# A change to a kernel

A Trainium2 kernel in Tile for eight cores. Each change is traced through the code before it is run; then its result is given, and at the end why.

## The inputs

From the reference program:

~~~python
D_MODEL = 2048
BATCH = 1
SEQ = 512
DEPTH = 1
SGU_WIDTH = D_MODEL // 2
SGU_CHUNK = 128
SGU_GROUPS = 8
SGU_GROUP_DIM = SGU_WIDTH // SGU_GROUPS
HY_WIDTH = D_MODEL // 2
HY_ORDER = 2
HY_SHORT = 3
HY_EMB = 33
HY_BANDS = (HY_EMB - 1) // 2
HY_FILTER_HIDDEN = 64
HY_DIRS = 2
HY_DECAY_TARGET = 1e-2
HY_FAST_DECAY = 0.3
HY_SLOW_DECAY = 1.5
HY_FILTER_INIT_SCALE = 0.05
N_BRANCHES = 2
D_FF = 4 * D_MODEL
IN_WIDTH = 2 * SGU_WIDTH + (HY_ORDER + 1) * HY_WIDTH + N_BRANCHES * D_MODEL
N_MOD = 6
DEEPNORM_ALPHA = (2.0 * DEPTH) ** 0.25
DEEPNORM_BETA = (8.0 * DEPTH) ** -0.25
LN_EPS = 1e-5
kernel_name = "hybrid_gmlp_hyena_deepnorm_adaln_block"
~~~

The reference program's inputs, by name, type and shape, before any split over the cores:

~~~text
x: bfloat16 [1, 512, 2048]
c: bfloat16 [1, 2048]
w_ada: bfloat16 [1, 2048, 12288]
b_ada: bfloat16 [1, 12288]
w_in: bfloat16 [1, 2048, 9216]
b_in: bfloat16 [1, 9216]
sgu_ln_g: bfloat16 [1, 1024]
sgu_ln_b: bfloat16 [1, 1024]
sgu_w: bfloat16 [1, 8, 128, 128]
sgu_b: bfloat16 [1, 8, 128]
hy_conv_w: bfloat16 [1, 3, 3072]
hy_conv_b: bfloat16 [1, 3072]
hy_w1: bfloat16 [1, 33, 64]
hy_b1: bfloat16 [1, 64]
hy_w2: bfloat16 [1, 64, 64]
hy_b2: bfloat16 [1, 64]
hy_freq: bfloat16 [1, 64]
hy_w3: bfloat16 [1, 64, 4096]
hy_skip: bfloat16 [1, 2, 1024]
w_branch_a: bfloat16 [1, 1024, 2048]
w_branch_b: bfloat16 [1, 1024, 2048]
w_o: bfloat16 [1, 2048, 2048]
b_o: bfloat16 [1, 2048]
ln1_g: bfloat16 [1, 2048]
ln1_b: bfloat16 [1, 2048]
w_m1: bfloat16 [1, 2048, 8192]
b_m1: bfloat16 [1, 8192]
w_m2: bfloat16 [1, 8192, 2048]
b_m2: bfloat16 [1, 2048]
ln2_g: bfloat16 [1, 2048]
ln2_b: bfloat16 [1, 2048]
~~~

## The kernel

This version passes the check below. Parts that the changes do not touch are left out, as marked.

~~~python
import math
from contextlib import contextmanager
import ml_dtypes
import numpy as np
import concourse.bass as bass
import concourse.tile as tile
from concourse import mybir
BF = mybir.dt.bfloat16
F32 = mybir.dt.float32
ACT = mybir.ActivationFunctionType
ALU = mybir.AluOpType
AX = mybir.AxisListType
GROUPS = [list(range(8))]
AXES = ("core_a", "core_b", "hbm")
L = 512
ALPHA = 2.0 ** 0.25
EPS = 1e-5
MAGIC = 1.5 * 2.0 ** 23
def input_shard_spec():
    return {
        "x": (None, AXES, None),
        "c": (None, AXES),
# ... lines 23 to 39 left out
def _split3(a):
    a = a.astype(np.float32)
    hi = a.astype(ml_dtypes.bfloat16)
    r = a - hi.astype(np.float32)
    mid = r.astype(ml_dtypes.bfloat16)
    lo = (r - mid.astype(np.float32)).astype(ml_dtypes.bfloat16)
    return hi, mid, lo
def _tiles(m):
    return np.ascontiguousarray(m.reshape(-1, 128, m.shape[1]).transpose(1, 0, 2))
def _constants():
    bf = ml_dtypes.bfloat16
# ... lines 51 to 73 left out
    eye = np.eye(128, dtype=np.float32)
    return dict(fdft=fdft, idft=idft, kdft=kdft, feats=np.ascontiguousarray(feats), win=win, eye=eye.astype(bf))
def kernel(tc, ins, outs):
    nc = tc.nc
    class Ordered:
        def __init__(self, eng, names):
            self.eng, self.names = eng, names
        def __getattr__(self, n):
            f = getattr(self.eng, n)
            if n not in self.names:
                return f
            return lambda *a, **k: tc.keep_in_program_order(f(*a, **k))
    v = Ordered(nc.vector, ("tensor_copy", "tensor_tensor", "tensor_scalar", "scalar_tensor_tensor", "tensor_reduce",
                            "reciprocal", "memset"))
    s = Ordered(nc.scalar, ("activation", "copy", "dma_start"))
    pool = Ordered(nc.gpsimd, ("tensor_scalar", "tensor_tensor"))
    pe = Ordered(nc.tensor, ("matmul", "transpose"))
    K = {n: nc.inline_tensor(a, name="const_" + n) for n, a in _constants().items()}
    I = {n: a for n, a in ins.items()}
    out = outs[0]
    dma = Ordered(nc.sync, ("dma_start",)).dma_start
    with tc.sbuf_pool(name="sb", bufs=1) as sb, tc.psum_pool(name="ps", bufs=1) as pp:
        def T(shape, dt=F32, name=None, tag=None):
            return sb.tile(list(shape), dt, name=name, tag=tag or name)
        def acc(name):
            return pp.tile([128, 512], F32, name=name, tag="acc", bufs=3)
        def ch(name):
            return pp.tile([128, 512], F32, name=name, tag="ch", bufs=3)
        turn = [0]
        def any_acc(name):
            turn[0] += 1
            return (acc, ch)[turn[0] % 2](name)
        def sm(name, shape=(128, 512), dt=F32):
            return pp.tile(list(shape), dt, name=name, tag="sm", bufs=2)
        def pinned(ins):
            seen = nc.cur_bb.bb.instructions
            at = next(i for i in range(len(seen) - 1, -1, -1) if seen[i] is ins)
            prev = next((i for i in reversed(seen[:at]) if i.engine == ins.engine), None)
            if prev is not None:
                tc.add_manual_dep(ins, prev.name, mybir.DependencyInfo(mybir.DependencyClass.NoSync, mybir.DependencyReason.DATA),
                                  reason="program order")
        @contextmanager
        def block(outs_, n, name):
            with tc.collective(replica_groups=GROUPS, shared_outs=outs_, sems=n, stream=name) as cc:
                for sig in cc.barrier_signals:
                    pinned(sig)
                yield cc
        def send(cc, i, dst, src, sync, pat, form="repeat"):
            inc = cc.remote_dma_broadcast_einops(dst, src, remote_sem=cc.sems[i], **{form: pat})
            pinned(cc.last_trigger.ins)
            cc.wait_inc(cc.sems[i], inc, acquire=[sync])
        def xchg(dst, src, pat, name):
            with block([dst], 1, name) as cc:
                send(cc, 0, dst, src, cc.shared_outs[0], pat)
# ... lines 128 to 132 left out
        def load_wada1(i):
            dma(out=wada1[:, :, i * 1024:(i + 1) * 1024], in_=wav[:, :, i * 1024:(i + 1) * 1024])
# ... lines 135 to 163 left out
        KS = [2 * r + j for j in range(2) for r in range(8)]
        def load_win(k):
            dma(out=win[:, k], in_=w5[k * 128:(k + 1) * 128, 2:5, bass.ds(pid * 128, 128)])
        def load_gate(g, a, z):
            dma(out=wgt[:, g, a:z, :], in_=w4[:, g, a:z, bass.ds(pid * 256, 256)])
        def load_uv(g, a, z):
            dma(out=wuv[:, g, a:z, :], in_=wz[:, g, a:z, bass.ds(pid * 128, 128)])
# ... lines 171 to 178 left out
        XP = ((0, 1024), (1024, 2048), (2048, 4096), (4096, 6144), (6144, 8192))
        xall = [xz[:, a:z].rearrange("p (r f) -> p r f", r=8) for a, z in XP]
        def xk(k):
            q, o = (k // 2, k % 2) if k < 4 else (1 + k // 4, k % 4)
            return xall[q].rearrange("p r (k t) -> p k r t", t=64)[:, o]
        def xf(k):
            return ct[:, k * 512:(k + 1) * 512]
        wo = ct[:, 8192:12288].rearrange("p (k c) -> p k c", c=256)
        gt = ct[:, 12288:14336].rearrange("p (n a c) -> p n a c", n=4, c=128)
# ... lines 188 to 197 left out
        def warm(n):
            p = acc("warm")
            for _ in range(n):
                pe.matmul(p[:].rearrange("p (n c) -> p n c", n=4), ones[:], ones[:].unsqueeze(1).to_broadcast([128, 4, 128]), start=True, stop=True)
        def transpose_x(j):
            for k in range(8):
                pe.transpose(pxt[j][:, k * 64:(k + 1) * 64], xt[:, (8 * j + k) * 128:(8 * j + k + 1) * 128], eye[0:64, 0:64])
# ... lines 205 to 210 left out
        pc = pp.tile([128, 2], BF, name="pc", tag="ch", bufs=3)
        pe.transpose(pc[:, 0:2], crow[:], eye[0:2, 0:2])
        csil = T([128, 2], BF, "csil")
        s.activation(csil[:], pc[:, 0:2], ACT.Silu)
        transpose_x(0)
        v.tensor_copy(xto[:, 0, :], pxt[0][:])
        mods = T([128, 96], F32, "mods")
        fb = T([64, 3], F32, "fb")
        h1 = T([64, 512], F32, "h1", tag="q4")
        hl = T([64, 2, 512], BF, "hl", tag="q3")
        def sin_layer(p_in, b, nm, mid=None):
            y = T([64, 512], F32, "sy" + nm, tag=f"q{b}")
            v.tensor_scalar(y[:], p_in, fb[:, 2:3], fb[:, b:b + 1], ALU.mult, ALU.add)
            if mid:
                mid()
            n = T([64, 512], F32, "sn" + nm, tag="q2")
            v.tensor_scalar(n[:], y[:], MAGIC, MAGIC, ALU.add, ALU.subtract)
            v.tensor_tensor(y[:], y[:], n[:], ALU.subtract)
            return y
        def first_layer():
            pr0 = pp.tile([128, 4], BF, name="pr0", tag="ch", bufs=3)
            pe.transpose(pr0[0:64, 0:3], rowsf[:], eye[0:3, 0:3])
            col0 = T([64, 3], F32, "col0")
            v.tensor_copy(col0[:], pr0[0:64, 0:3])
            v.tensor_scalar(fb[:, 2:3], col0[:, 2:3], 1.0 / (2 * math.pi), None, ALU.mult)
            v.tensor_scalar(fb[:, 0:2], col0[:, 0:2], fb[:, 2:3], None, ALU.mult)
            p1 = acc("p1")
            for i in range(3):
                pe.matmul(p1[0:64, :], w1[:], feats[:, i, :], start=(i == 0), stop=(i == 2))
            return p1
        def first_sin(p1, mid):
            y1 = sin_layer(p1[0:64, :], 0, "1", mid)
            y1s.append(y1)
        y1s = []
        def second_layer():
            p2 = acc("p2")
            for i in range(2):
                pe.matmul(p2[0:64, :], w2r[:], hl[:, i, :], start=(i == 0), stop=(i == 1))
            return p2
        def modpart(lo, hi, wsl, nm, p=None, mid=None):
            n = hi - lo
            pm = p or any_acc("pm" + nm)
            for q in range(n):
                if mid and q == n // 2:
                    mid()
                for j in range(2):
                    pe.matmul(pm[:, q:q + 1], wsl(j, q), csil[:, j:j + 1], start=(j == 0), stop=(j == 1))
            part = T([128, n], F32, "mpart" + nm)
            s.copy(part[:], pm[:, 0:n])
            return part
        def modsum(al, lo, hi):
            v.tensor_reduce(mods[:, lo:hi], al.rearrange("p r f -> p f r"), AX.X, ALU.add)
            v.tensor_tensor(mods[:, lo:hi], mods[:, lo:hi], badc[:, lo:hi], ALU.add)
        pb = sm("pb", (128, 96), BF)
        badc = T([128, 96], F32, "badc")
        def bias():
            pe.transpose(pb[:], badar[:], eye[0:96, 0:96])
            v.tensor_copy(badc[:], pb[:])
            v.tensor_scalar(badc[:, 16:32], badc[:, 16:32], 1.0, None, ALU.add)
        def mpiece(h, nm, p=None, mid=None):
            return modpart(0, 16, lambda j, q: wada1[:, j, (q // 8 * 16 + 8 * h + q % 8) * 128:(q // 8 * 16 + 8 * h + q % 8 + 1) * 128], nm, p=p, mid=mid)
        mv = mods[:, 0:32].rearrange("p (s h k) -> p h s k", s=2, h=2)
        bav = badc[:, 0:32].rearrange("p (s h k) -> p h s k", s=2, h=2)
        def modsum1(h, al):
            v.tensor_reduce(mv[:, h], al[:].rearrange("p r (s k) -> p s k r", s=2), AX.X, ALU.add)
            v.tensor_tensor(mv[:, h], mv[:, h], bav[:, h], ALU.add)
        def modulate(k):
            v.tensor_scalar(xf(k).rearrange("p (r t) -> p r t", r=8), xk(k), mods[:, 16 + k:17 + k], mods[:, k:k + 1], ALU.mult, ALU.add)
# ... lines 279 to 305 left out
        def more(n=1):
            for _ in range(n):
                if small:
                    small.pop(0)()
# ... lines 310 to 352 left out
        dma(out=wbb, in_=I["w_branch_b"][0].rearrange("(k p) c -> p k c", p=128))
        wada2 = rt[:].rearrange("p (b j c) -> p b j c", b=4, j=2)
        wm1 = rt[:].rearrange("p (b k c) -> p b k c", b=4, k=16)
        l2r = T([128, 3, 256], BF, "l2r")
        def load_ada(a, z):
            for i in range(a, z):
                dma(out=wada2[:, i], in_=wav[:, :, 4096 + i * 2048:6144 + i * 2048])
        w3p = T([64, 2, 2, 128], BF, "w3p", tag="a3")
        def w3_sums():
            v.tensor_tensor(w3p[:, 0], w3[:, 0:2], w3[:, 2:4], ALU.add)
            v.tensor_tensor(w3p[:, 1], w3[:, 0:2], w3[:, 2:4], ALU.subtract)
        def filt(n):
            p = (acc if n == 2 else sm)(f"pg{n}")
            pe.matmul(p[:], h2f[:, n * 128:(n + 1) * 128], w3p[:].rearrange("h a b c -> h (a b c)"), start=True, stop=True)
            v.tensor_tensor(gt[:, n], p[:].rearrange("p (a c) -> p a c", c=128),
                            wind[:, n, :].unsqueeze(1).to_broadcast([128, 4, 128]), ALU.mult)
            if n == 0:
                v.scalar_tensor_tensor(gt[0:1, 0, 0:2, :], skr[:], 1.0 / 512.0, gt[0:1, 0, 0:2, :], ALU.mult, ALU.add)
        pacc = {g: ch(f"pin{g}") for g in (2, 3, 4)}
        pg0 = [acc(f"pgt0{j}") for j in range(2)]
        def inproj(k):
            for g in (2, 3, 4):
                pe.matmul(pacc[g][:], win[:, k, g - 2, :], xf(k), start=(k == 0), stop=(k == 15))
            for j in range(2):
                pe.matmul(pg0[j][:], wgt[:, 0, k, j * 128:(j + 1) * 128], xf(k), start=(k == 0), stop=(k == 15))
        def spectrum(kt):
            ps = [sm(f"psp{kt}{a}") for a in range(2)]
            for a in range(2):
                for ri in range(2):
                    for n in range(2):
                        pe.matmul(ps[a][:, ri * 256:(ri + 1) * 256], kdft[:, ri, a, n, kt * 128:(kt + 1) * 128],
                                  gt[:, 2 * a + n, 2 * ri:2 * ri + 2, :].rearrange("p a c -> p (a c)"), start=(n == 0), stop=(n == 1))
            se = T([128, 512], F32, f"se{kt}", tag="q3")
            s.copy(se[:], ps[0][:])
            for a, op in ((0, ALU.add), (1, ALU.subtract)):
                v.tensor_tensor(spec[:, kt + 2 * a].rearrange("p a b c -> p (a b c)"), se[:], ps[1][:], op)
        mal = [T([128, 8, 16], F32, f"mal1{h}") for h in range(2)]
        xown = T([128, 8, 2, 64], BF, "xown", tag="st1")
        with block([mal[0][:], mal[1][:]] + xall, 7, "in") as cc:
            send(cc, 1, xall[0], xto[:, 0, 0:128], xall[0], "R p f -> S p R f")
            send(cc, 0, mal[0][:], mpa[:], mal[0][:], "R p f -> S p R f")
            send(cc, 6, xall[1], xto[:, 0, 128:256], xall[1], "R p f -> S p R f")
            send(cc, 4, xall[2], xto[:, 0, 256:512], xall[2], "R p f -> S p R f")
            def first_tiles():
                modsum1(0, mal[0])
                modulate(0)
                modulate(1)
            first_tiles()
            first_sin(p1, None)
            s.activation(h1[:], y1s[0][:], ACT.Sin, scale=6.283185)
            s.copy(hl[:, 0, :], h1[:])
            for k in range(2, 8):
                modulate(k)
            v.tensor_tensor(hl[:, 1, :], h1[:], hl[:, 0, :], ALU.subtract)
            inproj(0)
            inproj(1)
            transpose_x(1)
            s.copy(xto[:, 1, 0:256], pxt[1][:, 0:256])
            inproj(2)
            inproj(3)
            p2 = second_layer()
            mpb1 = mpiece(1, "b1", sm("pmb1"))
            y2 = sin_layer(p2[0:64, :], 1, "2")
            h2f = T([64, 512], BF, "h2f", tag="a4")
            s.activation(h2f[:], y2[:], ACT.Sin, scale=6.283185)
            send(cc, 2, mal[1][:], mpb1[:], mal[1][:], "R p f -> S p R f")
            send(cc, 3, xall[3], xto[:, 1, 0:256], xall[3], "R p f -> S p R f")
            s.copy(xto[:, 1, 256:512], pxt[1][:, 256:512])
            send(cc, 5, xall[4], xto[:, 1, 256:512], xall[4], "R p f -> S p R f")
            for k in range(4, 8):
                inproj(k)
            modsum1(1, mal[1])
            for k in range(8, 12):
                modulate(k)
            w3_sums()
            for k in range(12, 16):
                modulate(k)
        load_ada(0, 2)
        wsT = T([128, 128], BF, "wsT")
        rsr = T([1, 128], F32, "rsr", tag="vsq")
        lbr = T([1, 128], F32, "lbr")
        cola = T([128, 21], F32, "cola")
        rb = T([128, 128], F32, "rb")
        def sgu_rows(i):
            if i == 0:
                pwt = sm("pwt", (128, 128), BF)
                pe.transpose(pwt[:], sgw[:], eye[:])
                s.copy(wsT[:], pwt[:])
            elif i == 1:
                prs = sm("prs")
                pe.matmul(prs[0:1, 0:128], ones[:, 0:1], wsT[:], start=True, stop=True)
                s.copy(rsr[:], prs[0:1, 0:128])
                s.copy(lbr[:], lbrb[:])
            elif i == 2:
                prb = sm("prb")
                pe.matmul(prb[:, 0:128], lbr[:], rsr[:], start=True, stop=False)
                pe.matmul(prb[:, 0:128], ones[0:1, :], sbrb[:], start=False, stop=True)
                s.copy(rb[:], prb[:, 0:128])
            else:
                pra = sm("pra", (128, 21), BF)
                pe.transpose(pra[:], rowsa[:], eye[0:21, 0:21])
                s.copy(cola[:], pra[:])
        for i in range(8, 16):
            inproj(i)
            if i == 9:
                filt(0)
                sgu_rows(0)
            if i == 10:
                filt(1)
                sgu_rows(1)
            if i == 11:
                filt(2)
                filt(3)
            if i == 12:
                spectrum(0)
            if i == 13:
                sgu_rows(2)
                sgu_rows(3)
            if i == 14:
                spectrum(1)
        zc = T([128, 3, 512], BF, "zc", tag="SZ")
        zps = [T([128, 514], F32, f"zp{g}", tag=f"z{g}") for g in range(3)]
        c0s = [T([128, 512], F32, f"cv{g}", tag=("q0", "q1", "q4")[g]) for g in range(3)]
        for g in range(3):
            v.memset(zps[g][:, 0:1], 0.0)
            v.memset(zps[g][:, 513:514], 0.0)
        def conv_a(g):
            s.activation(zps[g][:, 1:513], pacc[2 + g][:], ACT.Identity, bias=cola[:, 2 + g:3 + g])
            s.activation(c0s[g][:], zps[g][:, 0:512], ACT.Identity, bias=cola[:, 18 + g:19 + g], scale=cola[:, 9 + g:10 + g])
        def conv_v(g):
            zp, c0 = zps[g], c0s[g]
            v.scalar_tensor_tensor(c0[:], zp[:, 1:513], cola[:, 12 + g:13 + g], c0[:], ALU.mult, ALU.add)
            v.scalar_tensor_tensor(zc[:, g, :], zp[:, 2:514], cola[:, 15 + g:16 + g], c0[:], ALU.mult, ALU.add)
        ut = T([128, 4, 128], BF, "ut0", tag="b0")
        x1t = T([128, 4, 128], BF, "x1t", tag="b1")
        def fold(src):
            eo = T([128, 2, 256], BF, f"eo{src}", tag=("b2", "b3")[src])
            v.tensor_tensor(eo[:, 0, :], zc[:, src, 0:256], zc[:, src, 511:255:-1], ALU.add)
            v.tensor_tensor(eo[:, 1, :], zc[:, src, 0:256], zc[:, src, 511:255:-1], ALU.subtract)
            return eo
        def tok_major(src, dst, eo):
            p = sm(f"pzt{src}", (128, 512), BF)
            for n in range(4):
                pe.transpose(p[:, n * 128:(n + 1) * 128], eo[:, n // 2, n % 2 * 128:n % 2 * 128 + 128], eye[:])
            v.tensor_copy(dst[:].rearrange("p n c -> p (n c)"), p[:])
        gates = [[T([128, 512], BF, f"gate{g}{j}") for j in range(2)] for g in range(2)]
        pv = []
        def open_gate(g, j, p):
            s.activation(gates[g][j][:], p[:], ACT.Sigmoid, bias=cola[:, 5 + 2 * g + j:6 + 2 * g + j])
        def gate_steps():
            pv.append(acc("pv"))
            pe.matmul(pv[0][:].rearrange("p (n c) -> p n c", n=4), ones[0:1, :], vbr[:].unsqueeze(1).to_broadcast([1, 4, 128]),
                      start=True, stop=False, skip_group_check=True)
            for k in range(16):
                for n in range(4):
                    pe.matmul(pv[0][:, n * 128:(n + 1) * 128], xf(k)[:, n * 128:(n + 1) * 128], wuv[:, 1, k, :],
                              start=False, stop=(k == 15 and n == 3), skip_group_check=True)
                yield
            p = acc("pu")
            for k in range(16):
                pe.matmul(p[:], wuv[:, 0, k, :], xf(k), start=(k == 0), stop=(k == 15))
                if k == 15:
                    s.activation(uT[:], p[:], ACT.Gelu, bias=cola[:, 0:1])
                yield
            for j in range(2):
                p = acc(f"pgt1{j}")
                for k in range(16):
                    pe.matmul(p[:], wgt[:, 1, k, j * 128:(j + 1) * 128], xf(k), start=(k == 0), stop=(k == 15))
                    if k == 15:
                        open_gate(1, j, p)
                    yield
        steps = gate_steps()
        def fill(n):
            for _ in range(n):
                next(steps, None)
        conv_a(0)
        conv_v(0)
        eo = fold(0)
        open_gate(0, 0, pg0[0])
        conv_a(1)
        conv_a(2)
        open_gate(0, 1, pg0[1])
        uT = T([128, 512], BF, "uT", tag="a0")
        fill(13)
        tok_major(0, ut, eo)
        conv_v(1)
        eo = fold(1)
        fill(3)
        vg = T([128, 4, 128], F32, "vg", tag="q5")
        vst = T([128, 8], F32, "vst")
        vsq = T([128, 128], F32, "vsq")
        for n in range(4):
            s.activation(vg[:, n, :], pv[0][:, n * 128:(n + 1) * 128], ACT.Gelu, accum_out=vst[:, n:n + 1])
        for n in range(4):
            s.activation(vsq[:], vg[:, n, :], ACT.Square, accum_out=vst[:, 4 + n:5 + n])
        s.copy(wada2[0:1, 2:4, 0, 0:1], vst[0:1, 0:2].unsqueeze(2))
        load_ada(2, 4)
        vsa = T([128, 8, 8], F32, "vsa")
        with block([vsa[:], xown[:], yall[0], yall[1]], 4, "y") as cc:
            send(cc, 0, vsa[:], vst[:], vsa[:], "R p f -> S p R f")
            send(cc, 3, xown[:].rearrange("p r j t -> p r (j t)"),
                 xto[:].rearrange("p h (s q) -> p (h s) q", s=4), xown[:].rearrange("p r j t -> p r (j t)"),
                 "R p S f -> S p R f", "rearrange")
            yfs = [T([128, 4, 128], BF, f"yf{i}", tag=("b3", "a1")[i]) for i in range(2)]
            def forward(o, u):
                pf = [ch(f"pf{o}{i}") for i in range(2)]
                for i in range(2):
                    for kt in range(4):
                        for n in range(2):
                            pe.matmul(pf[i][:, kt * 128:(kt + 1) * 128], fdft[:, i, n, kt * 128:(kt + 1) * 128], u[:, 2 * i + n, :],
                                      start=(n == 0), stop=(n == 1))
                return pf
            def product(o, pf):
                uc = pf[0][:].rearrange("p (k c) -> p k c", c=128)
                us = pf[1][:].rearrange("p (k c) -> p k c", c=128)
                kr = spec[:, :, 0, o, :]
                ki = spec[:, :, 1, o, :]
                tmp = [T([128, 4, 128], BF, f"ct{i}", tag=f"q{i}") for i in range(4)]
                v.tensor_tensor(tmp[0][:], uc, kr, ALU.mult)
                v.tensor_tensor(tmp[3][:], uc, ki, ALU.mult)
                v.tensor_tensor(tmp[1][:], us, ki, ALU.mult)
                v.tensor_tensor(yfs[0][:], tmp[0][:], tmp[1][:], ALU.subtract)
                v.tensor_tensor(tmp[2][:], us, kr, ALU.mult)
                v.tensor_tensor(yfs[1][:], tmp[2][:], tmp[3][:], ALU.add)
            t2 = [T([128, 512], F32, f"cvt{i}", tag=f"z{i}") for i in range(2)]
            for i in range(2):
                pool.tensor_scalar(t2[i][:], zps[2][:, 1 + i:513 + i], cola[:, 14 + 3 * i:15 + 3 * i], None, ALU.mult)
                pool.tensor_tensor(zc[:, 2, :] if i else c0s[2][:], c0s[2][:], t2[i][:], ALU.add)
            pf = forward(0, ut)
            fill(3)
            tok_major(1, x1t, eo)
            product(0, pf)
            fill(13)
            pi = ch("pi0")
            for i in range(2):
                for n in range(2):
                    for kt in range(4):
                        c = (2 * i + n) * 128
                        pe.matmul(pi[:, c:c + 128], idft[:, i, kt, n * 128:(n + 1) * 128], yfs[i][:, kt, :], start=(kt == 0), stop=(kt == 3))
            ut1 = T([128, 4, 128], BF, "ut1", tag="b2")
            um = [T([128, 2, 256], BF, f"um{i}", tag=f"q{i}") for i in range(2)]
            pih = pi[:].rearrange("p (i c) -> p i c", i=2)
            xh = x1t[:].rearrange("p (i n) c -> p i (n c)", i=2)
            for i in range(2):
                v.tensor_tensor(um[i][:], pih, xh if i == 0 else xh[:, ::-1, :], ALU.mult)
            for i in range(2):
                v.tensor_tensor(ut1[:, 2 * i:2 * i + 2, :].rearrange("p n c -> p (n c)"), um[i][:, 0, :], um[i][:, 1, :], ALU.add)
            prw = sm("prw", (128, 16), BF)
            pe.transpose(prw[:, 0:15], rowsb[:], eye[0:15, 0:15])
            colb = T([128, 15], F32, "colb")
            v.tensor_copy(colb[:], prw[:, 0:15])
            fill(7)
            vs = T([128, 8], F32, "vs")
            v.tensor_reduce(vs[:], vsa[:].rearrange("p r f -> p f r"), AX.X, ALU.add)
            v.tensor_scalar(vs[:], vs[:], 1.0 / 1024.0, None, ALU.mult)
            vm2 = T([128, 4], F32, "vm2")
            v.tensor_tensor(vm2[:], vs[:, 0:4], vs[:, 0:4], ALU.mult)
            v.tensor_tensor(vm2[:], vs[:, 4:8], vm2[:], ALU.subtract)
            vr = T([128, 4], F32, "vr")
            v.tensor_scalar(vm2[:], vm2[:], EPS, None, ALU.add)
            s.activation(vm2[:], vm2[:], ACT.Sqrt)
            v.reciprocal(vr[:], vm2[:])
            vn = T([128, 4, 128], BF, "vn", tag="a2")
            for n in range(4):
                v.tensor_scalar(vn[:, n, :], vg[:, n, :], vs[:, n:n + 1], vr[:, n:n + 1], ALU.subtract, ALU.mult)
            pf = forward(1, ut1)
            product(1, pf)
            fill(9)
            pmx = sm("pmx")
            for n in range(4):
                pe.matmul(pmx[:, n * 128:(n + 1) * 128], vn[:, n, :], wsT[:], start=True, stop=True)
            mx = T([128, 4, 128], F32, "mx", tag="q4")
            v.scalar_tensor_tensor(mx[:], pmx[:].rearrange("p (n q) -> p n q", q=128), colb[:, 0:1],
                                   rb[:].unsqueeze(1).to_broadcast([128, 4, 128]), ALU.mult, ALU.add)
            ya = T([128, 512], BF, "ya", tag="a3")
            v.tensor_tensor(ya[:], mx[:].rearrange("p n q -> p (n q)"), uT[:], ALU.mult)
            send(cc, 1, yall[0], ya[:], yall[0], "R p f -> S p R f")
            fill(10)
            pi = ch("pi1")
            for i in range(2):
                for kt in range(4):
                    pe.matmul(pi[:, i * 256:(i + 1) * 256], yfs[i][:, kt, :], idft[:, i, kt, :], start=(kt == 0), stop=(kt == 3))
            yb = T([128, 512], BF, "yb", tag="b4")
            di = T([128, 256], F32, "di", tag="q2")
            s.copy(di[:], pi[:, 256:512])
            sd = T([128, 2, 256], F32, "sd", tag="q3")
            v.tensor_tensor(sd[:, 0, :], pi[:, 0:256], di[:], ALU.add)
            v.tensor_tensor(sd[:, 1, :], pi[:, 0:256], di[:], ALU.subtract)
            v.tensor_tensor(yb[:, 0:256], sd[:, 0, :], zc[:, 2, 0:256], ALU.mult)
            v.tensor_tensor(yb[:, 511:255:-1], sd[:, 1, :], zc[:, 2, 511:255:-1], ALU.mult)
            send(cc, 2, yall[1], yb[:], yall[1], "R p f -> S p R f")
            v.tensor_copy(wo[0:1, 0, 0:1], yb[0:1, 0:1])
            dma(out=wo, in_=I["w_o"][0].rearrange("(k p) c -> p k c", p=128))
        fill(1)
        p = any_acc("pmb")
        for q in range(48):
            if q % 6 == 0:
                fill(1)
            for j in range(2):
                pe.matmul(p[:, q:q + 1], wada2[:, q // 16, j, q % 16 * 128:(q % 16 + 1) * 128], csil[:, j:j + 1], start=(j == 0), stop=(j == 1))
        fill(64)
        mpb = T([128, 48], F32, "mpb")
        s.copy(mpb[:], p[:, 0:48])
        malb = T([128, 8, 48], F32, "malb", tag="mal")
        mixall = ct[:, 0:8192].rearrange("p (h r j f) -> p h r j f", h=2, r=8, j=2)
        qall = T([128, 2, 8, 2, 258], BF, "qall", tag="RD")
        stall = T([8, 2, 2, 512], BF, "stall", tag="SZ")
        malg = T([128, 8, 16], F32, "malg")
        ta = T([128, 2, 512], F32, "ta", tag="RJ")
        m1v = I["w_m1"][0].rearrange("(k p) c -> p k c", p=128)
        m2v = I["w_m2"][0].rearrange("(r f p) c -> p f r c", r=8, f=8)
        wm2 = et[:].rearrange("p (f r c) -> p f r c", f=8, r=8)
        def load_wm1(c):
            for q in range(2):
                dma(out=wm1[:, c, 8 * q:8 * q + 8, :], in_=m1v[:, 8 * q:8 * q + 8, c * 256:(c + 1) * 256])
        def bra(h):
            hs = slice(h * 256, (h + 1) * 256)
            for j in range(2):
                p = acc(f"pa{h}{j}")
                for k in range(8):
                    pe.matmul(p[:, 0:256], wba[:, k, j * 128:(j + 1) * 128], yall[0][:, k, hs], start=(k == 0), stop=(k == 7))
                v.tensor_tensor(ta[:, j, hs], p[:, 0:256], gates[0][j][:, hs], ALU.mult)
        lng = T([128, 32], F32, "lng")
        own = T([128, 4, 2], F32, "own")
        gall = T([128, 16], F32, "gall")
        ball = T([128, 16], F32, "ball")
        gown = T([128, 2], F32, "gown")
        gbo = T([128, 2], F32, "gbo")
        with block([mixall, qall[:], stall[:], malg[:], malb[:]], 12, "mid") as cc:
            send(cc, 11, malb[:], mpb[:], malb[:], "R p f -> S p R f")
            plr = sm("plr", (128, 32), BF)
            pe.transpose(plr[:], lrow[:], eye[0:32, 0:32])
            v.tensor_copy(lng[:], plr[:])
            bra(0)
            for h in range(2):
                hs = slice(h * 256, (h + 1) * 256)
                for j in range(2):
                    mix = T([128, 256], BF, f"mix{h}{j}", tag=f"b{2 * h + j}")
                    p = ch(f"pbh{h}{j}")
                    for k in range(8):
                        pe.matmul(p[:, 0:256], wbb[:, k, j * 128:(j + 1) * 128], yall[1][:, k, hs], start=(k == 0), stop=(k == 7))
                    tb = T([128, 256], F32, f"tb{j}", tag=("a2", "a4")[j])
                    v.tensor_tensor(tb[:], p[:, 0:256], gates[1][j][:, hs], ALU.mult)
                    v.tensor_tensor(mix[:], tb[:], ta[:, j, hs], ALU.add)
                    send(cc, 2 * h + j, mixall[:, h, :, j, :], mix[:], mixall[:, h, :, j, :], "R p f -> S p R f")
                if h:
                    v.tensor_copy(wm1[0:1, 0, 0:16:8, 0:1], mix[0:1, 0:2].unsqueeze(2))
                    load_wm1(0)
                if h == 0:
                    bra(1)
            modsum(malb[:], 32, 80)
            for i in range(3):
                v.tensor_copy(own[:, i, :], mods[:, bass.ds(pidv * 2 + (32 + 16 * i), 2)])
            v.tensor_tensor(gbo[:], own[:, 0, :], colb[:, 1:3], ALU.mult)
            xb = [T([128, 512], F32, f"xb{j}", tag=f"q{2 + j}") for j in range(2)]
            for j in range(2):
                v.tensor_scalar(xb[j][:].rearrange("p (r t) -> p r t", t=64), xown[:, :, j, :], ALPHA, gbo[:, j:j + 1], ALU.mult, ALU.add)
            v.scalar_tensor_tensor(gown[:], own[:, 2, :], 1.0, colb[:, 3:5], ALU.add, ALU.mult)
            v.scalar_tensor_tensor(gall[:], mods[:, 64:80], 1.0, lng[:, 0:16], ALU.add, ALU.mult)
            v.scalar_tensor_tensor(ball[:], mods[:, 64:80], 1.0, lng[:, 16:32], ALU.add, ALU.mult)
            v.tensor_tensor(ball[:], ball[:], mods[:, 48:64], ALU.add)
            qf = qall[:, 0].rearrange("p r j f -> p (r j) f")
            v.tensor_copy(qf[:, :, 256], gall[:])
            v.tensor_copy(qf[:, :, 257], ball[:])
            r1 = T([128, 2, 512], F32, "r1", tag="RJ")
            rbf = T([128, 2, 512], BF, "rbf", tag="q4")
            rsq = T([128, 2, 512], BF, "rsq", tag="q5")
            def project(h, j):
                hs = slice(h * 256, (h + 1) * 256)
                q = T([128, 256], BF, f"qs{h}{j}", tag=("b4", "a3", "b2", "b3")[2 * h + j])
                p = any_acc(f"po{h}{j}")
                for i, k in enumerate(KS):
                    pe.matmul(p[:, 0:256], wo[:, k, j * 128:(j + 1) * 128], mixall[:, h, k // 2, k % 2, :], start=(i == 0), stop=(i == 15))
                v.scalar_tensor_tensor(r1[:, j, hs], p[:, 0:256], own[:, 0, j:j + 1], xb[j][:, hs], ALU.mult, ALU.add)
                s.activation(q[:], r1[:, j, hs], ACT.Copy, scale=gown[:, j:j + 1])
                v.tensor_copy(rbf[:, j, hs], r1[:, j, hs])
                s.activation(rsq[:, j, hs], r1[:, j, hs], ACT.Square)
                send(cc, 4 + 2 * h + j, qall[:, h, :, j, 0:256], q[:], qall[:, h, :, j, :], "R p f -> S p R f")
                if h == 0 and j == 1:
                    v.tensor_copy(wm1[0:1, 1, 0:16:8, 0:1], q[0:1, 0:2].unsqueeze(2))
                    load_wm1(1)
            def sums(h):
                hs = slice(h * 256, (h + 1) * 256)
                pst = sm(f"pst{h}")
                for i, t in ((0, rbf), (1, rsq)):
                    for j in range(2):
                        pe.matmul(pst[0:1, i * 256:(i + 1) * 256], ones[:, 0:1], t[:, j, hs], start=(j == 0), stop=(j == 1))
                st = T([1, 2, 512], BF, f"st{h}", tag=("z1", "st1")[h])
                v.tensor_copy(st[:, 0, :], pst[0:1, :])
                v.tensor_tensor(st[:, 1, :], pst[0:1, :], st[:, 0, :], ALU.subtract)
                send(cc, 8 + h, stall[:, h], st[:], stall[:, h], "R p a f -> S (R p) a f")
                if h == 0:
                    v.tensor_copy(wm1[0:1, 2, 0:16:8, 0:1], st[0:1, 0, 0:2].unsqueeze(2))
                    load_wm1(2)
            project(0, 0)
            project(0, 1)
            project(1, 0)
            sums(0)
            project(1, 1)
            mpg = modpart(80, 96, lambda j, q: wada2[:, 3, j, q * 128:(q + 1) * 128], "g")
            load_wm1(3)
            for j, n in enumerate(("ln2_g", "ln2_b", "b_m2")):
                dma(out=l2r[:, j, :], in_=I[n][:, :].to_broadcast([128, 256]))
            abr = T([128, 256], BF, "abr", tag="z1")
            dma(out=abr[:], in_=I["ln1_b"][:, bass.ds(pid * 256, 256)].to_broadcast([128, 256]))
            send(cc, 10, malg[:], mpg[:], malg[:], "R p f -> S p R f")
            def up(h, f):
                n = 258 if h == 0 else 256
                p = any_acc(f"pm1{h}{f}")
                for i, k in enumerate(KS):
                    pe.matmul(p[:, 0:n], wm1[:, f // 2, k, f % 2 * 128:f % 2 * 128 + 128], qall[:, h, k // 2, k % 2, 0:n],
                              start=(i == 0), stop=(i == 15))
                return p
            pm = {(0, 0): up(0, 0)}
            sums(1)
        mub = T([128, 512], F32, "mub", tag="z0")
        std = T([128, 512], F32, "std", tag="z2")
        var = T([128, 512], F32, "var", tag="q0")
        gb = T([128, 8, 2], F32, "gb")
        rst2 = T([128, 4], F32, "rst2")
        rst = T([128, 4], F32, "rst")
        fall0 = T([128, 8, 8, 256], BF, "fall0", tag="RB")
        fall = [fall0[:], ct[:].rearrange("p (f r c) -> p f r c", f=8, r=8)]
        ftb = T([128, 4, 256], BF, "ftb", tag="q1")
        def stats(h):
            hs = slice(h * 256, (h + 1) * 256)
            ps = sm(f"pstb{h}")
            for i in range(2):
                pe.matmul(ps[:], ones[0:8, :], stall[:, h, i, :], start=(i == 0), stop=(i == 1))
            v.tensor_scalar(mub[:, hs], ps[:, 0:256], 1.0 / 2048.0, None, ALU.mult)
            v.tensor_tensor(var[:, hs], mub[:, hs], mub[:, hs], ALU.mult)
            v.scalar_tensor_tensor(var[:, hs], ps[:, 256:512], 1.0 / 2048.0, var[:, hs], ALU.mult, ALU.subtract)
            v.tensor_scalar(var[:, hs], var[:, hs], EPS, None, ALU.add)
            s.activation(std[:, hs], var[:, hs], ACT.Sqrt)
        def tok_scale(h):
            hs = slice(h * 256, (h + 1) * 256)
            pr2 = sm(f"pr2{h}")
            for n in range(2):
                for q in range(2):
                    c = q * 256 + n * 128
                    for i in range(2):
                        pe.matmul(pr2[:, 2 * q + n:2 * q + n + 1], stall[:, h, i, c:c + 128], ones[0:8, 0:1], start=(i == 0), stop=(i == 1))
            ms = T([128, 2, 2], F32, f"ms{h}")
            m2 = T([128, 2], F32, f"mm{h}")
            v.tensor_scalar(ms[:].rearrange("p q n -> p (q n)"), pr2[:, 0:4], 1.0 / 2048.0, None, ALU.mult)
            v.tensor_tensor(m2[:], ms[:, 0, :], ms[:, 0, :], ALU.mult)
            v.scalar_tensor_tensor(m2[:], ms[:, 1, :], EPS, m2[:], ALU.add, ALU.subtract)
            s.activation(m2[:], m2[:], ACT.Sqrt)
            v.reciprocal(rst[:, 2 * h:2 * h + 2], m2[:])
            v.tensor_tensor(rst2[:, 2 * h:2 * h + 2], rst[:, 2 * h:2 * h + 2], rst[:, 2 * h:2 * h + 2], ALU.mult)
        dg = T([128, 2, 128], F32, "dg", tag="q3")
        dgh = T([128, 2, 2, 128], BF, "dgh", tag="a0")
        g2b = T([128, 256], F32, "g2b", tag="gate00")
        gbm2 = T([128, 256], F32, "gbm2", tag="gate01")
        x1 = T([128, 2, 512], BF, "x1", tag="q2")
        lg = T([128, 2], F32, "lg")
        def g2_diag():
            v.tensor_scalar(lg[:], colb[:, 3:5], ALPHA, None, ALU.mult)
            for j in range(2):
                v.tensor_scalar(dg[:, j, :], eye[:], own[:, 3, j:j + 1], None, ALU.mult)
            v.tensor_copy(dgh[:, 0], dg[:])
            v.tensor_tensor(dgh[:, 1], dg[:], dgh[:, 0], ALU.subtract)
        def g2_rows():
            pg2 = sm("pg2")
            for i in range(2):
                pe.matmul(pg2[:, 0:256], ones[:], dgh[:, i].rearrange("p j c -> p (j c)"), start=(i == 0), stop=(i == 1))
            v.tensor_copy(g2b[:], pg2[:, 0:256])
            v.tensor_tensor(gbm2[:], g2b[:], l2r[:, 2, :], ALU.mult)
            v.scalar_tensor_tensor(gbm2[:], abr[:], ALPHA, gbm2[:], ALU.mult, ALU.add)
        def residual(h, j):
            hs = slice(h * 256, (h + 1) * 256)
            v.tensor_tensor(r1[:, j, hs], r1[:, j, hs], mub[:, hs], ALU.subtract)
            v.tensor_scalar(x1[:, j, hs], r1[:, j, hs], lg[:, j:j + 1], None, ALU.mult)
        sall = [T([128, 8, 4 if n == 3 else 2], F32, f"sall{n}") for n in range(4)]
        with block(fall + [sall[0][:]], 17, "ffn") as cc:
            for h in range(2):
                hs = slice(h * 256, (h + 1) * 256)
                for f in range(8):
                    p = pm[h, f] if (h, f) in pm else up(h, f)
                    if f == 0:
                        pm[h, 1] = up(h, 1)
                        pm[h, 2] = up(h, 2)
                        stats(h)
                    if h == 0:
                        v.tensor_scalar(gb[:, f, 0:1], p[:, 256:257], -1.0, None, ALU.mult)
                        v.tensor_tensor(gb[:, f, 1:2], p[:, 257:258], colb[:, 7 + f:8 + f], ALU.add)
                    a = T([128, 256], F32, f"fa{f % 2}", tag=("a2", "a4")[f % 2])
                    v.scalar_tensor_tensor(a[:], mub[:, hs], gb[:, f, 0:1], p[:, 0:256], ALU.mult, ALU.add)
                    v.scalar_tensor_tensor(a[:], std[:, hs], gb[:, f, 1:2], a[:], ALU.mult, ALU.add)
                    ft = T([128, 256], BF, f"ft{f}", tag=("b4", "a3", "b0", "b1")[f])[:] if f < 4 else ftb[:, f - 4, :]
                    if h == 0:
                        v.tensor_copy(wm2[0:1, f, 0, 0:1], a[0:1, 0:1])
                        dma(out=wm2[:, f], in_=m2v[:, f])
                    s.activation(a[:], a[:], ACT.Relu)
                    s.activation(ft, a[:], ACT.Square)
                    send(cc, 8 * h + f, fall[h][:, f], ft, fall[h][:, f], "R p f -> S p R f")
                    if f == 3 and h == 0:
                        modsum(malg[:], 80, 96)
                        v.tensor_copy(own[:, 3, :], mods[:, bass.ds(pidv * 2 + 80, 2)])
                    if f == 4 and h == 0:
                        g2_diag()
                    if f == 7:
                        tok_scale(h)
# ... lines 856 to 861 left out
            def down(n):
                p = any_acc(f"pm2{n}")
                fo = fall[n // 2][:, :, :, (n % 2) * 128:(n % 2) * 128 + 128]
                r2 = T([128, 256], F32, f"r2_{n % 2}", tag=("gate10", "a0")[n % 2])
# ... lines 866 to 869 left out
                for q in range(parts):
                    cs = slice(q * w, (q + 1) * w)
                    if q:
                        p = any_acc(f"pm2{n}h")
                    for f in range(8):
                        for r in range(8):
# ... lines 876 to 885 left out
                    else:
                        s.activation(r2s[:, cs], r2[:, cs], ACT.Square, scale=2048.0 ** -0.5, accum_out=s2[:, 1, q:q + 1])
                return r2, s2[:].rearrange("p a b -> p (a b)")
            def norm(n, r2):
                m2 = T([128, 2], F32, f"m2_{n % 2}")
# ... lines 891 to 902 left out
                v.scalar_tensor_tensor(yo[:], r2[:], rs2[:], l2r[:, 1, :], ALU.mult, ALU.add)
                return yo
            r2, s2 = down(0)
            send(cc, 16, sall[0][:], s2, sall[0][:], "R p f -> S p R f")
# ... lines 907 to 920 left out
~~~

## The check

Each version is built for the chip and then run in the instruction-level simulator with its race detector on. The run must end, and the outputs must be finite and agree with the reference within bounds. A version can fail by a data race, a semaphore race, a deadlock, NaN or inf, wrong values, a read of memory that it has not written, or a refusal by the build. The simulator fills memory that was never written with NaN and refuses most reads of bytes that still belong to an earlier tile. Tile gives a tile its slot at its first write; tiles of one tag take their slots in the order in which the code first writes them, while other ready work may be reordered; a deadlock over slots is found when the kernel is built. The race detector takes semaphore waits and drains, with what follows from them, as order. Queue order serves between TensorE's matmuls and transposes, except in the row-tile case below; on another engine it does not order a compute instruction's write after an earlier compute instruction's read, whatever the distance. It also counts as data races, when nothing orders them, two engines on one PSUM bank and 32-partition quadrant, reads included; two matmuls from different row tiles of one tiling mode into one bank and quadrant; and two Pool instructions in which different Q7 cores both read or both write the same 16 partitions, the cores being counted from each operand's start partition. A wait on an engine's compute instruction covers its earlier compute instructions. Most reads of SBUF or PSUM bytes last written under another tensor's name are refused, padding included.

## Change 1, to the kernel above

~~~diff
--- before.py
+++ after.py
@@ -562,6 +562,11 @@
                             pe.matmul(pf[i][:, kt * 128:(kt + 1) * 128], fdft[:, i, n, kt * 128:(kt + 1) * 128], u[:, 2 * i + n, :],
                                       start=(n == 0), stop=(n == 1))
                 return pf
+            def spill(pf):
+                us = [T([128, 512], BF, f"us{i}", tag=("q0", "q4")[i]) for i in range(2)]
+                for i in range(2):
+                    s.copy(us[i][:], pf[i][:])
+                return us
             def product(o, pf):
                 uc = pf[0][:].rearrange("p (k c) -> p k c", c=128)
                 us = pf[1][:].rearrange("p (k c) -> p k c", c=128)
@@ -602,6 +607,7 @@
             colb = T([128, 15], F32, "colb")
             v.tensor_copy(colb[:], prw[:, 0:15])
             fill(7)
+            pf = spill(forward(1, ut1))
             vs = T([128, 8], F32, "vs")
             v.tensor_reduce(vs[:], vsa[:].rearrange("p r f -> p f r"), AX.X, ALU.add)
             v.tensor_scalar(vs[:], vs[:], 1.0 / 1024.0, None, ALU.mult)
@@ -615,9 +621,17 @@
             vn = T([128, 4, 128], BF, "vn", tag="a2")
             for n in range(4):
                 v.tensor_scalar(vn[:, n, :], vg[:, n, :], vs[:, n:n + 1], vr[:, n:n + 1], ALU.subtract, ALU.mult)
-            pf = forward(1, ut1)
+            pmb = acc("pmb")
+            mq = list(range(48))
+            def mod_fill():
+                fill(1)
+                for q in mq[:2]:
+                    for j in range(2):
+                        pe.matmul(pmb[:, q:q + 1], wada2[:, q // 16, j, q % 16 * 128:(q % 16 + 1) * 128], csil[:, j:j + 1], start=(j == 0), stop=(j == 1))
+                del mq[:2]
             product(1, pf)
-            fill(9)
+            for _ in range(9):
+                mod_fill()
             pmx = sm("pmx")
             for n in range(4):
                 pe.matmul(pmx[:, n * 128:(n + 1) * 128], vn[:, n, :], wsT[:], start=True, stop=True)
@@ -627,7 +641,8 @@
             ya = T([128, 512], BF, "ya", tag="a3")
             v.tensor_tensor(ya[:], mx[:].rearrange("p n q -> p (n q)"), uT[:], ALU.mult)
             send(cc, 1, yall[0], ya[:], yall[0], "R p f -> S p R f")
-            fill(10)
+            for _ in range(5):
+                mod_fill()
             pi = ch("pi1")
             for i in range(2):
                 for kt in range(4):
@@ -643,16 +658,11 @@
             send(cc, 2, yall[1], yb[:], yall[1], "R p f -> S p R f")
             v.tensor_copy(wo[0:1, 0, 0:1], yb[0:1, 0:1])
             dma(out=wo, in_=I["w_o"][0].rearrange("(k p) c -> p k c", p=128))
-        fill(1)
-        p = any_acc("pmb")
-        for q in range(48):
-            if q % 6 == 0:
-                fill(1)
-            for j in range(2):
-                pe.matmul(p[:, q:q + 1], wada2[:, q // 16, j, q % 16 * 128:(q % 16 + 1) * 128], csil[:, j:j + 1], start=(j == 0), stop=(j == 1))
-        fill(64)
+            while mq:
+                mod_fill()
+            fill(64)
         mpb = T([128, 48], F32, "mpb")
-        s.copy(mpb[:], p[:, 0:48])
+        s.copy(mpb[:], pmb[:, 0:48])
         malb = T([128, 8, 48], F32, "malb", tag="mal")
         mixall = ct[:, 0:8192].rearrange("p (h r j f) -> p h r j f", h=2, r=8, j=2)
         qall = T([128, 2, 8, 2, 258], BF, "qall", tag="RD")
~~~

### Trace

1. Hunks in order.
 - Hunk 1 adds `spill(pf)`: two BF tiles `us0`, `us1`, [128, 512], tags "q0" and "q4", each written by `s.copy` from a `ch` PSUM tile.
 - Hunk 2 puts `pf = spill(forward(1, ut1))` after `fill(7)`, ahead of the `vs`/`vm2`/`vn` chain.
 - Hunk 3 removes `pf = forward(1, ut1)` at the old place, takes `pmb = acc("pmb")`, and defines `mod_fill`: one gate step plus two columns of the 48-column product. Nine `mod_fill` calls replace `fill(9)`.
 - Hunk 4 turns `fill(10)` into five `mod_fill` calls.
 - Hunk 5 removes the loop after the block and its `any_acc("pmb")`, drains `mq` and the gate steps inside the block, and reads `pmb` in the copy to `mpb`.

2. Hunk 1, operands. `s.copy(us[i][:], pf[i][:])` reads fp32 PSUM and writes bf16 SBUF on ScalarE. The Trainium skill's page on PSUM lets ScalarE read PSUM at any dtype, and its narrow-write rule concerns PSUM outputs only. Each `pf` tile is [128, 512] fp32, which is 2 KiB, one bank. `forward` writes kt 0..3 times 128 columns, so all 512 columns are filled before the copy. The operands are legal.

3. Hunk 1, tags. `T` allocates from `sb`, opened with `bufs=1`, so every tag has a single slot.
 - Occupants of "q0" up to this place, by first write: `sy1` (tag `q{b}` with b=0), `cv0`, `ct0` of the first `product`, `um0`, then the new `us0`.
 - `um0` is last read by `v.tensor_tensor(ut1[...], um[i][:, 0, :], um[i][:, 1, :], ALU.add)` with i=0. `forward(1, ut1)` needs `ut1`, so `um0` is finished before `us0` gets its data, and `us0` can take the slot.
 - Occupants of "q4": `h1`, `cv2`, then `us1`, then `mx`. `cv2` is last read by the Pool add into `zc[:, 2, :]`, which depends on nothing later, so `us1` can take its slot. Its own readers sit in `product(1, pf)`, ahead of `mx`.

4. Who follows `us0` in "q0"? The next tile of that tag must not be first written before the last read of `us0`. After the `spill`, the next tiles under a "q" tag come from `product(1, pf)`, whose body the diff leaves alone:
 - `uc = pf[0][:].rearrange("p (k c) -> p k c", c=128)`, where `pf[0]` is now `us0`;
 - `us = pf[1][:].rearrange(...)`, now `us1`;
 - `tmp = [T([128, 4, 128], BF, f"ct{i}", tag=f"q{i}") for i in range(4)]`, so `tmp[0]` has tag "q0", `tmp[3]` tag "q3", and so on.
 The first instruction is `v.tensor_tensor(tmp[0][:], uc, kr, ALU.mult)`. It is the first write of `tmp[0]`, so this is where `tmp[0]` asks for the "q0" slot. It is also a read of `us0`, which owns that slot.

5. Can the slot be freed in time? A tile is released after all its accessors. The accessors of `us0` are the `s.copy` that writes it, the `tmp[0]` multiply and `v.tensor_tensor(tmp[3][:], uc, ki, ALU.mult)`. The `tmp[0]` multiply cannot start without the slot, and the slot is not released until that multiply has run. That is an instruction waiting for itself through one slot. Running the `tmp[3]` multiply earlier does not help, since the first multiply remains an accessor.

6. Does anything open this cycle? A second buffer would, but `bufs=1` is given on the pool and `T` passes no other count. Treating the output as an in-place write into `us0` would, but `tmp[0]` is a separate tile with its own name, `ct0`. In the first product, `product(0, pf)`, `pf` is the `forward` result in PSUM under "ch", so there `tmp[0]` waits only on `cv0`, which is read no later than the `conv_v(0)` chain. The conflict belongs to the second call alone, and the printed lines show it whole. The finding is a slot deadlock, met when the scheduler reaches that multiply at build time.

7. The other inputs in that call. `us1` sits in "q4", and `tmp` uses q0 to q3 only, so the reads `us * ki` and `us * kr` raise no such cycle. `yfs[0]` and `yfs[1]` (tags "b3" and "a1") are rewritten after the `pi0` matmuls that read them, through tile dependencies.

8. Hunk 2, the `ch` slots. Three buffers: `pi0`, `pf10`, `pf11`, then `pi1`. `pi0` is read by the `um` multiplies ahead of `ut1`. The `pf1*` tiles are now freed by the ScalarE copies, before `pi1`. The removed placement carried no explicit wait; `vn` and `vs` do not touch the moved tiles.

9. Hunk 3, count of gate steps. `gate_steps` yields 16 (`pv`) + 16 (`pu`) + 32 (two `pgt1`) = 64. Before this place 13 + 3 + 3 + 13 + 7 = 39 are spent. Trip 1 of `mod_fill` is step 40, k=7 of `pgt10`, then columns 0 and 1. Trip 9 is step 48, which ends `pgt10` and issues its `open_gate`; columns 16 and 17 follow. Hunk 4 takes trips 10 to 14, steps 49 to 53, columns 18 to 27. The drain takes trips 15 to 24, steps 54 to 63, columns 28 to 47, and `fill(64)` runs step 64 and then finds the generator empty.

10. `acc` slots for that order. First writes run `pv`, `pu`, `pgt10`, `pmb`, `pgt11`. `pv` is read out by the Gelu activations and `pu` by the `uT` activation at step 32. When `pgt11` is first written at step 49, `pmb` is open and `pgt10` has been read by its sigmoid. At most three are live, against `bufs=3`, so this tag does not block.

11. PSUM flags in `pmb`. Each column q is a closed pair, `start=(j == 0)` then `stop=(j == 1)`, with nothing else written to that bank between j=0 and j=1. A later column's start clears bits over the bank and leaves data alone, as the Trainium skill's page on PSUM states. The gate tiles are in other slots, each a bank. Values would hold.

12. Data of `wada2`. `load_ada(0, 2)` fills blocks 0 and 1, and `load_ada(2, 4)` runs before the "y" block opens. Column 32 is the first to index block 2, at trip 17. The first writes into `wm1`, the same `rt` bytes, come in the "mid" block, after these reads in code order, and Tile tracks that overlap.

13. Hunk 5, the parity of `turn`. One `any_acc` call fewer swaps `acc` and `ch` for the later calls: `po00` onward, `mpg`, `up`. Each tag has three slots. `up(0, 0)`, `up(0, 1)` and `up(0, 2)` split two and one over the tags, which fits. `down` is partly left out, and its calls are not judged. `s.copy(mpb[:], pmb[:, 0:48])` follows all 48 columns.

14. Weighing. The accumulator interleave of hunks 3 to 5 traces clean in the printed lines. The spill tile `us0` shares the one-slot tag "q0" with `tmp[0]`, whose first write reads `us0`. This is certain on every schedule, because it is a dependency of one instruction on itself, and it is met at build, before any simulated race or value could appear. The forecast is a slot deadlock found while the kernel is built.

Verdict before the run: it deadlocks (chance of passing: 3 in 100).

### Result

The version deadlocked.

~~~text
concourse.bass_interp.DeadlockException: Deadlock detected!
Tile ct0_807 (needed by I-811, InstTensorTensor from kernel.py::85) is waiting for a slot of tag 'q0' of pool 'sb' (bufs=1); all of that tag's slots are held by us0_787.
If the tiles on a line above must be live at the same time, raise bufs= for their tag or give some of them another tag.
Core 0, ins I-812, InstTensorTensor from kernel.py::85 deadlocked waiting for instruction I-811, InstTensorTensor from kernel.py::85 to start in instruction I-812
Core 0, ins I-813, InstTensorTensor from kernel.py::85 deadlocked waiting for instruction I-812, InstTensorTensor from kernel.py::85 to start in instruction I-813
Core 0, ins I-872, InstRemoteDMABroadcastHostgenTriggerAnt from kernels/tile_own_3408
~~~

## Trying a fix

Steps 4 and 5 found this fault: I-811 is the first write of `ct0_807` and a reader of `us0_787`, the holder of the only "q0" slot. The repair needs a tag outside q0 to q3; "z2" is idle between `zp2` and `std`.

~~~diff
--- before.py
+++ after.py
@@ -564,5 +564,5 @@
                 return pf
             def spill(pf):
-                us = [T([128, 512], BF, f"us{i}", tag=("q0", "q4")[i]) for i in range(2)]
+                us = [T([128, 512], BF, f"us{i}", tag=("z2", "q4")[i]) for i in range(2)]
                 for i in range(2):
                     s.copy(us[i][:], pf[i][:])
~~~

`zp2` is last read by the second Pool multiply, which waits for nothing after the spill, and `std` is first written in `stats`, after `product(1, pf)`. `us0` takes 1024 bytes of a slot sized for 2056, so space does not grow. `us1` in "q4" lies between `cv2` and `mx`. What remains is the extra bf16 rounding of the second forward transform, the swapped `any_acc` turns in `down`, partly left out, and any left-out use of "z2". These risks look small. Chance of passing: 88 in 100.

The patched version passed the check.

The pass confirms that moving `us0` alone cures the fault, with values in bounds; the patched version was not run on a chip. It gives up no part of the change. Its only new order comes through the "z2" slot: the first write of `us0` waits for the last use of `zp2`, and the first write of `std` waits for the last use of `us0`. The cause's "needs a tag outside q0 to q3" is too strong: `ct1` and `ct2` are first written after both reads of `us0`, so "q1" or "q2" would also serve. Left-out uses of "z2" were left open.

## Why change 1 failed

The rule is that an instruction cannot both claim a one-slot tag's slot by its first write and read the tile that still holds that slot. It comes from the code (`bufs=1`, the tags), the stated check (a slot is given at first write) and the message. Before the change, `product` read the `ch` PSUM tiles from `forward`, which take no "q" slot; that protected these lines.

On a chip. The build stops while the instructions are being ordered, so no program exists and nothing reaches a chip.

The trace in hindsight. The forecast was right, and by the real cause. Steps 4 and 5 decided it. Step 9 recounts: 13 + 3 + 3 + 13 + 7 = 39 steps spent, 64 in all, trips 1 to 9 covering steps 40 to 48. Step 12's column 32 at trip 17 recounts too. Step 10's `acc` order holds too.

Step 13 left `down` unjudged because its lines are partly left out. The failing run could not settle that doubt, or the `pmb` interleave of steps 9 to 12, since the build stopped first. The patched version changes only the tag of `us0`, so its pass settles them in the simulator for the change as a whole. Step 7's judgement that "q4" raises no such cycle is borne out as well: `us1` kept that tag in the patched version.

To carry over. When a change moves an operand from PSUM into an SBUF tile under an existing one-slot tag, check the tags of the tiles that its reader first writes: a reader whose output takes the slot its own input holds can never start.
